# A change to a kernel

A Trainium2 kernel in raw Bass. Each change is traced through the code before it is run; then its result is given, and at the end why.

## The inputs

From the reference program:

~~~python
D_MODEL = 1024
BATCH = 1
SEQ = 256
DEPTH = 2
CHUNK = 64
D_MIX = D_MODEL
D_SSM = D_MIX // 2
SSM_GROUP_DIM = 16
SSM_GROUPS = D_SSM // SSM_GROUP_DIM
SSM_STATE = 64
D_ATTN = D_MIX - D_SSM
HEAD_DIM = 64
N_HEADS = D_ATTN // HEAD_DIM
N_KV_HEADS = 2
GQA_GROUP = N_HEADS // N_KV_HEADS
WINDOW = 128
WINDOW_CHUNKS = WINDOW // CHUNK
D_IN = D_SSM + D_ATTN + 2 * N_KV_HEADS * HEAD_DIM
D_FF = 2816
N_EXPERTS = 8
TOP_K = 2
D_FF_EXPERT = 3584
MOE_BLOCK = 128
N_DENSE = (DEPTH + 1) // 2
N_MOE = DEPTH // 2
RMS_EPS = 1e-6
NEG_INF = -1e30
kernel_name = "hybrid_s5_swa_sink_moe_adaln_trunk"
~~~

The reference program's inputs, by name, type and shape:

~~~text
x: float32 [1, 256, 1024]
c: float32 [1, 1024]
norm_mix_g: float32 [2, 1024]
norm_ffn_g: float32 [2, 1024]
w_ada: float32 [2, 1024, 6144]
b_ada: float32 [2, 6144]
w_in: float32 [2, 1024, 1280]
ssm_lam_re: float32 [2, 32, 64]
ssm_lam_im: float32 [2, 32, 64]
ssm_b_re: float32 [2, 32, 64, 16]
ssm_b_im: float32 [2, 32, 64, 16]
ssm_c_re: float32 [2, 32, 16, 64]
ssm_c_im: float32 [2, 32, 16, 64]
ssm_d: float32 [2, 512]
ssm_log_step: float32 [2, 32]
ssm_w_glu: float32 [2, 512, 512]
attn_sinks: float32 [2, 8]
out_norm_ssm_g: float32 [2, 512]
out_norm_attn_g: float32 [2, 512]
w_out: float32 [2, 1024, 1024]
ffn_w_gate: float32 [1, 1024, 2816]
ffn_w_up: float32 [1, 1024, 2816]
ffn_w_down: float32 [1, 2816, 1024]
moe_w_router: float32 [1, 1024, 8]
moe_w_gate: float32 [1, 8, 1024, 3584]
moe_w_up: float32 [1, 8, 1024, 3584]
moe_w_down: float32 [1, 8, 3584, 1024]
final_norm_g: float32 [1024]
~~~

## The kernel

This version passes the check below. Parts that the changes do not touch are left out, as marked.

~~~python
import math
from contextlib import ExitStack
import concourse.bass as bass
from concourse import mybir
F32 = mybir.dt.float32
F32R = mybir.dt.float32r
I32 = mybir.dt.int32
ALU = mybir.AluOpType
ACT = mybir.ActivationFunctionType
AX = mybir.AxisListType.X
P = 128
D = 1024
KC = D // P
T = 256
TT = T // P
DEPTH = 2
D_SSM, GROUP, STATE = 512, 16, 64
UT = D_SSM // P
PAIRS = (D_SSM // GROUP) * STATE // P
GT = P // GROUP
HD, HEADS, KVH = 64, 8, 2
HPK = HEADS // KVH
CH = 64
NCH = T // CH
D_FF = 2816
FT = D_FF // P
E, F_E = 8, 3584
FE_T = F_E // P
FG = F_E // 512
CAP = P
JOBS = E * (T // CAP)
EPS = 1e-6
NEG = -1e30
TWO_PI_HI = 6.28125
TWO_PI_MID = math.floor((2 * math.pi - TWO_PI_HI) * 2 ** 21) / 2 ** 21
TWO_PI_LO = 2 * math.pi - TWO_PI_HI - TWO_PI_MID
ROUND = 1.5 * 2.0 ** 23
SLOTS = 7
UNIT = 1024
SPLITS = 4
PER_JOB = 4 * FG + FE_T // 2
UPJ = 2 * PER_JOB
PRM = {}
# ... lines 44 to 48 left out
N_PRM = _at
CST = {}
# ... lines 51 to 54 left out
N_CST = _at
SH_M, SC_M, G_M, SH_F, SC_F, G_F = range(6)
def build(nc, x, small, prm, bc, cst, w_ada, b_ada, w_in, w_glu, w_out, w_gate, w_up, w_down,
          moe_gate, moe_up, moe_down, final_g, out):
    with ExitStack() as ctx:
        sem = lambda name: ctx.enter_context(nc.semaphore(name))
        at = [(nc.sbuf_base + 63) // 64 * 64]
        def place(name, shape, dt=F32, offset=None):
            size = 4
            for n in shape[1:]:
                size *= n
            if offset is None:
                offset = at[0]
                at[0] += (size + 63) // 64 * 64
            return nc.alloc_sbuf_tensor_at(name, shape, dt, offset=offset)
        def region(nbytes):
            start = at[0]
            at[0] += nbytes
            return start
        ring = place("ring", [P, SLOTS, 2048])
        r_split = region(4 * 8192)
# ... lines 76 to 150 left out
        mod_acc = place("mod_acc", [P, 3, 512], offset=r_acc)
        mod_diag = place("mod_diag", [P, 4, P], offset=r_acc + 4096)
        lg = place("lg", [P, TT, E])
        top = place("top", [P, TT, 8])
        idx = place("idx", [P, TT, 8], mybir.dt.uint32)
        idx_f = place("idx_f", [P, TT, 8])
        g1 = place("g1", [P, TT])
        g2 = place("g2", [P, TT])
        oh1 = place("oh1", [P, TT, E])
        oh2 = place("oh2", [P, TT, E])
        chosen = place("chosen", [P, TT, JOBS + 1])
        rank = place("rank", [P, TT, JOBS + 1])
        gate_of = place("gate_of", [P, TT, JOBS + 1])
        over_f = place("over_f", [P, 1])
        over = place("over", [P, 1], I32)
        assert at[0] <= nc.sbuf_usable_end, at[0]
        ps = ctx.enter_context(nc.psum_tensor("ps", [P, 8, 512], F32))
        Y_BANK = (6, 1)
        def mod_bank(m):
            if m < 10:
                return (0, 1, 6, 7)[m] if m < 4 else 0
            return m % 2 if m < 10 + len(GU_MODS) else 2 + m % 2
        def const(name):
            a, b = CST[name]
            return k_st[:, a:b]
        def par(l, name):
            a, b = PRM[name]
            return prms[:, l, a:b]
        ident, ones = const("ident"), const("ones")
        mask_ch = const("mask_ch")
        mask_st = const("mask_st").rearrange("p (a g) -> p a g", g=GT)
        c_col = smalls[:, 0:KC]
        w_router = smalls[:, KC:KC + KC * E].rearrange("p (k e) -> p k e", e=E)
        loaded = [sem(f"slot{i}_loaded") for i in range(SLOTS)]
        c_in, params_in, const_in, x_in, bc_in, gbias_in, fg_in, stored = (
            sem(n) for n in ("c_in", "params_in", "const_in", "x_in", "bc_in", "gbias_in", "fg_in", "stored"))
        c_silu, c_spread = sem("c_silu"), sem("c_spread")
        mod_psum, mod_taken, mod_summed, mod_mix, mod_ffn = (
            sem(n) for n in ("mod_psum", "mod_taken", "mod_summed", "mod_mix", "mod_ffn"))
        x_updated, squares, variance, deviation, normed = (
            sem(n) for n in ("x_updated", "squares", "variance", "deviation", "normed"))
        turned, hT_dve, hT_act = sem("turned"), sem("hT_dve"), sem("hT_act")
        projected, proj_out = sem("projected"), sem("proj_out")
        sv_step, sv_angle, sv_trig, sv_ready = (sem(n) for n in ("sv_step", "sv_angle", "sv_trig", "sv_ready"))
        table0, table0_sin, table0_cos, table1 = (sem(n) for n in ("table0", "table0_sin", "table0_cos", "table1"))
        bcs_read, matrices, bu_psum, bu_used, scanned, rotated = (
            sem(n) for n in ("bcs_read", "matrices", "bu_psum", "bu_used", "scanned", "rotated"))
        y_psum, y_skip, y_gelu = sem("y_psum"), sem("y_skip"), sem("y_gelu")
        glu_psum, glu_sig, ssm_sq, attn_sq, ss_psum = (
            sem(n) for n in ("glu_psum", "glu_sig", "ssm_sq", "attn_sq", "ss_psum"))
        kz_zero = sem("kz_zero")
        scores, shifted, exps, probs, probs_T, pT_act, pv_psum = (
            sem(n) for n in ("scores", "shifted", "exps", "probs", "probs_T", "pT_act", "pv_psum"))
        head_var, head_dev, head_ready = sem("head_var"), sem("head_dev"), sem("head_ready")
        out_psum, hT_high, hT_split, gu_silu, gu_out, a_high, a_split, down_psum = (
            sem(n) for n in ("out_psum", "hT_high", "hT_split", "gu_silu", "gu_out", "a_high", "a_split", "down_psum"))
        logits, diff, diff_e, picked, rank_psum, routed = (
            sem(n) for n in ("logits", "diff", "diff_e", "picked", "rank_psum", "routed"))
        e_high, e_low, e_free = sem("e_high"), sem("e_low"), sem("e_free")
        e_silu, e_prod, e_turned, eT_high, eT_ready = (
            sem(n) for n in ("e_silu", "e_prod", "e_turned", "eT_high", "eT_ready"))
        sel_made, sel_turned, selT_ready, gathered, hg_mod, hg_high, hg_ready = (
            sem(n) for n in ("sel_made", "sel_turned", "selT_ready", "gathered", "hg_mod", "hg_high", "hg_ready"))
        zeroed, y_out, scattered, last_scattered, added = (
            sem(n) for n in ("zeroed", "y_out", "scattered", "last_scattered", "added"))
        dve_step, dve_job, act_step, pool_step = (
            sem(n) for n in ("dve_step", "dve_job", "act_step", "pool_step"))
        def chain(eng, s):
            done = [0]
            def link(ins):
                done[0] += 1
                ins.then_inc(s, 1)
                eng.wait_ge(s, done[0])
            return link
        stream = []
        def cols(w, k0, kn, c0, cn):
            return w.rearrange("(k p) n -> p k n", p=P)[:, k0:k0 + kn, c0:c0 + cn]
        ON_DVE = [(0, cg) for cg in range(5, 12)] + [(1, cg) for cg in range(12)]
        MODS = [(0, cg) for cg in range(12)] + [(1, cg) for cg in range(12)]
        def of_dve(l, cg):
            return KC - 2 if l == 0 and cg < 10 else KC
        def stream_mod(l, cg):
            for half in range(2):
                if (l, cg) in ON_DVE and (half == 0 or of_dve(l, cg) == KC):
                    used = (mod_summed, ON_DVE.index((l, cg)) + 1)
                else:
                    used = (mod_psum, MODS.index((l, cg)) + 1)
                stream.append((cols(w_ada[l], 4 * half, 4, 512 * cg, 512), (4, 512), used))
            at_mod[l, cg] = len(stream) - 2
        UNITS = [("u", 0), ("u", 1), ("u", 2), ("u", 3), ("q", 0), ("q", 1), ("q", 2), ("q", 3),
                 ("v", 0), ("k", 0), ("v", 1), ("v", 2)]
        def in_chunk(kind, which):
            c = {"u": 0, "q": 4, "k": 8, "v": 9}[kind] + (0 if kind == "v" else which)
            return c // 2, P * (c % 2)
        FFN_MODS = MODS[10:]
        GG = FT // 2
        GU_MODS = (0, 2, 3, 4, 6, 7, 8)
        DOWN_MODS = (0, 1, 2, 3, 4, 6, 7)
        at_mod, at_in, at_glu, at_out, at_gu, at_down = {}, {}, {}, {}, {}, {}
        for l in range(DEPTH):
            if l == 0:
                for cg in range(4):
                    stream_mod(0, cg)
            for i in range(5):
                at_in[l, i] = len(stream)
                last = max(n for n, (kind, which) in enumerate(UNITS) if in_chunk(kind, which)[0] == i)
                stream.append((cols(w_in[l], 0, KC, 256 * i, 256), (KC, 256), (projected, 12 * l + last + 1)))
                if l == 0:
                    for cg in ((), (4, 5), (6,), (7,), (8, 9))[i]:
                        stream_mod(0, cg)
            at_glu[l] = len(stream)
            stream.append((cols(w_glu[l], 0, UT, 0, D_SSM), (UT, D_SSM), (glu_psum, 4 * l + 4)))
            for n in range(4):
                at_out[l, n] = len(stream)
                stream.append((cols(w_out[l], 4 * (n // 2), 4, 512 * (n % 2), 512), (4, 512),
                               (out_psum, 5 * l + (1, 3, 5, 5)[n])))
            if l == 0:
                for g in range(GG):
                    at_gu[g] = len(stream)
                    for i, w in enumerate((w_gate, w_up)):
                        stream.append((cols(w[0], 0, KC, 256 * g, 256), (KC, 256), (e_low, 4 * g + 2 * i + 2)))
                    if g in GU_MODS:
                        stream_mod(*FFN_MODS[GU_MODS.index(g)])
                for n in range(GG):
                    at_down[n] = len(stream)
                    stream.append((cols(w_down[0], 2 * n, 2, 0, D), (2, D), (e_low, 4 * GG + 2 * n + 2)))
                    if n in DOWN_MODS:
                        stream_mod(*FFN_MODS[len(GU_MODS) + DOWN_MODS.index(n)])
        U0 = 6 * GG
        base = len(stream)
        def slot(n, shape):
            return ring[:, n % SLOTS, :].rearrange("p (a b) -> p a b", a=shape[0])
        def chunk(eng, n):
            eng.wait_ge(loaded[n % SLOTS], 16 * (n // SLOTS + 1))
            return slot(n, stream[n][1])
        assert PER_JOB % SLOTS == 0 and UPJ % SPLITS == 0 and 4 * GG % SPLITS == 0 and len(FFN_MODS) == len(GU_MODS) + len(DOWN_MODS)
        turns = PER_JOB // SLOTS
        def loaded_by(job, k):
            return 16 * ((base + k) // SLOTS + 1) + 16 * turns * job
        block = ctx.enter_context(nc.Block())
        @block.sync
        def _(sp):
            sp.dma_start(smalls[:], small).then_inc(c_in, 16)
            def load(n):
                src, shape, _ = stream[n]
                if n >= SLOTS:
                    s, v = stream[n - SLOTS][2]
                    sp.wait_ge(s, v)
                sp.dma_start(slot(n, shape), src).then_inc(loaded[n % SLOTS], 16)
            for n in range(base):
                load(n)
                if n == 3:
                    sp.dma_start(xs[:], x[0].rearrange("(t p) d -> p t d", p=P)).then_inc(x_in, 16)
            def load_job(job, expert, first=False):
                def expert_cols(w, k0, kn, c0, cn):
                    return w[bass.ds(expert, 1)].rearrange("a (k p) n -> p (a k) n", p=P)[:, k0:k0 + kn, c0:c0 + cn]
                for k in range(PER_JOB):
                    if k < 4 * FG:
                        w = (moe_gate, moe_up)[k // 2 % 2][0]
                        src, shape = expert_cols(w, 4 * (k % 2), 4, 512 * (k // 4), 512), (4, 512)
                    else:
                        src, shape = expert_cols(moe_down[0], 2 * (k - 4 * FG), 2, 0, D), (2, D)
                    if first and k < SLOTS:
                        sp.wait_ge(*stream[base + k - SLOTS][2])
                    else:
                        sp.wait_ge(e_low, U0 + UPJ * job + 2 * (k - SLOTS + 1))
                    sp.dma_start(slot(base + k, shape), src).then_inc(loaded[(base + k) % SLOTS], 16)
            load_job(0, 0, first=True)
            with sp.Fori(1, E) as job:
                load_job(job, job)
            sp.wait_ge(routed, 1)
            more = sp.value_load(over[0:1, 0:1], min_val=0, max_val=1)
            with sp.If(more > 0):
                with sp.Fori(E, JOBS) as job:
                    load_job(job, job - E)
            with sp.Else():
                sp.nop()
            for t in range(TT):
# ... lines 329 to 331 left out
        def double(ops, l, m, part, link, tmp):
# ... lines 333 to 337 left out
            if part == "cos":
                new, a, b, join = cos_t[:, :, n:2 * n], c0, s0, ALU.subtract
            else:
                new, a, b, join = sin_t[:, :, n:2 * n], s0, c0, ALU.add
            ops.tensor_tensor(new, a, cl, ALU.mult)
            link(ops.tensor_tensor(tt, b, sl, ALU.mult))
            return ops.tensor_tensor(new, new, tt, join)
        def first_columns(ops, l, link, levels, tmp):
            if 0 in levels:
                ops.memset(cos_t[:, :, 0:1], 1.0)
                link(ops.memset(sin_t[:, :, 0:1], 0.0))
            for m in levels:
                link(double(ops, l, m, "cos", link, tmp))
                ins = double(ops, l, m, "sin", link, tmp)
                if m < levels[-1]:
                    link(ins)
            return ins
        @block.gpsimd
        def _(pool):
            link = chain(pool, pool_step)
            def load_params(l):
                if l:
                    pool.wait_ge(e_free, SPLITS + 4 * GG)
                pool.dma_start(bcs[:], bc[l]).then_inc(bc_in, 16)
            def load_gate(dst, src, s):
                pool.dma_start(dst[:], src.partition_broadcast(P)).then_inc(s, 16)
# ... lines 364 to 416 left out
            make_matrices(0)
            load_gate(gate_m, b_ada[0, G_M * D:(G_M + 1) * D], gbias_in)
            load_gate(gate_f, b_ada[0, G_F * D:(G_F + 1) * D], gbias_in)
            pool.wait_ge(table0, 1)
            pool.wait_ge(matrices, 1)
# ... lines 422 to 426 left out
            pool.wait_ge(gbias_in, 32)
            load_gate(gate_m, b_ada[1, G_M * D:(G_M + 1) * D], gbias_in)
            pool.wait_ge(bu_used, 8)
            pool.wait_ge(out_psum, 5)
            pool.wait_ge(mod_psum, 9)
            pool.wait_ge(gbias_in, 48)
            load_gate(gate_f1, b_ada[1, G_F * D:(G_F + 1) * D], gbias_in)
            pool.wait_ge(turned, 8)
            first_columns(nc.gpsimd, 1, link, range(8), tab_t[1]).then_inc(table1, 1)
# ... lines 436 to 443 left out
        def _(act):
            link = chain(act, act_step)
            A = nc.scalar.activation
            def norm(n):
                for t in range(TT):
                    act.wait_ge(x_updated, 2 * (n - 1) + t + 1) if n else act.wait_ge(x_in, 16)
                    if n == 2:
                        act.wait_ge(table1, 1)
                    A(xn[:, t, :], xs[:, t, :], ACT.Square, accum_out=sq_sum[:, t:t + 1]).then_inc(squares, 1)
                    act.wait_ge(variance, 2 * n + t + 1)
                    A(rstd[:, t:t + 1], rstd[:, t:t + 1], ACT.Sqrt).then_inc(deviation, 1)
            def modulate(n):
                which = n % 2
                act.wait_ge((mod_mix, mod_ffn)[which], n // 2 + 1)
                act.wait_ge(turned, 4 * (n + 1))
                if which == 0:
                    act.wait_ge(bcs_read, n // 2 + 1)
                for kc in range(4, KC):
                    A(hT[:, kc, :], ps[:, 2 + kc // 2, 256 * (kc % 2):256 * (kc % 2) + 256], ACT.Identity,
                      bias=mod_s[:, which, kc:kc + 1], scale=mod_a[:, which, kc:kc + 1]).then_inc(hT_act, 1)
# ... lines 464 to 475 left out
            for l in range(DEPTH):
# ... lines 477 to 479 left out
                def gelu(u):
                    act.wait_ge(y_skip, 4 * l + u + 1)
                    A(yT[:, u, :], yT[:, u, :], ACT.Gelu_apprx_tanh).then_inc(y_gelu, 1)
                for n, (kind, which) in enumerate(UNITS):
# ... lines 484 to 488 left out
                    elif kind == "k":
                        act.wait_ge(kz_zero, l + 1)
                        link(nc.scalar.copy(kz[0:HD, 0, :], ps[0:HD, 7, 0:T]))
                        nc.scalar.copy(kz[HD:P, 1, :], ps[HD:P, 7, 0:T]).then_inc(proj_out, 1)
                    else:
                        nc.scalar.copy(vt[:, which, :], ps[:, 7, 0:P]).then_inc(proj_out, 1)
                    if n in (8, 10):
# ... lines 496 to 516 left out
                    def high(g, i):
                        src = chunk(act, at_gu[g] + i // 2)
                        act.wait_ge(e_free, 4 * g + i + 1)
                        nc.scalar.copy(w_hi[i][:], src[:, 4 * (i % 2):4 * (i % 2) + 4, :]).then_inc(e_high, 1)
# ... lines 521 to 523 left out
                if l == 0:
# ... lines 525 to 528 left out
                    def silu(g):
                        act.wait_ge(e_free, SPLITS + 4 * (g + 1))
                        if g:
                            act.wait_ge(gu_out, g)
                        A(sil[:], ps[:, 2 + 2 * (g % 2), :], ACT.Silu).then_inc(gu_silu, 1)
                    for g in range(GG):
                        for i in range(4):
                            if g or i >= 2:
                                high(g, i)
                        if g:
                            silu(g - 1)
                    silu(GG - 1)
                    for n in range(GG):
                        src = chunk(act, at_down[n])
                        for i in range(2):
                            u = 4 * GG + 2 * n + i
                            act.wait_ge(e_free, u + 1)
                            nc.scalar.copy(w_hi[u % SPLITS][:], src[:, i, :]).then_inc(e_high, 1)
                        act.wait_ge(gu_out, GG if n == 0 else n + 1)
                        if n >= 2:
                            act.wait_ge(e_free, SPLITS + 4 * GG + 2 * n - 2)
# ... lines 550 to 554 left out
            def gathered_high(job):
                for h in range(2):
                    act.wait_ge(hg_mod, 2 * job + h + 1)
                    nc.scalar.copy(hg_hi[:, 4 * h:4 * h + 4, :], hg[:, 4 * h:4 * h + 4, :]).then_inc(hg_high, 1)
            def products_out(job):
                act.wait_ge(e_free, U0 + UPJ * job + SPLITS)
                act.wait_ge(scattered, 2 * job)
                for h in range(2):
                    nc.scalar.copy(y_sb[:, 512 * h:512 * h + 512], ps[:, 6 + h, :]).then_inc(y_out, 1)
            def act_job(job, first=False):
                for k in range(PER_JOB):
# ... lines 566 to 579 left out
                    g = (k - 5) // 4
                    if (k - 5) % 4 == 0 and 0 <= g < FG:
                        act.wait_ge(e_free, U0 + UPJ * job + SPLITS + 2 * (4 * g + 4))
                        act.wait_ge(e_prod, FG * job + g)
                        A(e_sil[:], ps[:, g % 2, :], ACT.Silu).then_inc(e_silu, 1)
                    g = (k - 10) // 4
                    if (k - 10) % 4 == 0 and 0 <= g < FG:
                        act.wait_ge(e_turned, FG * job + g + 1)
                        nc.scalar.copy(eT_hi[:, 4 * g:4 * g + 4, :].rearrange("p f n -> p (f n)"),
# ... lines 589 to 602 left out
        def _(dve):
            link = chain(dve, dve_step)
            V = nc.vector
            TTo, TS, STT = V.tensor_tensor, V.tensor_scalar, V.scalar_tensor_tensor
            def norm_tile(n, t):
                one = slice(t, t + 1)
                dve.wait_ge(squares, 2 * n + t + 1)
                TS(rstd[:, one], sq_sum[:, one], 1.0 / D, EPS, ALU.mult, ALU.add).then_inc(variance, 1)
                dve.wait_ge(deviation, 2 * n + t + 1)
                link(V.reciprocal(rstd[:, one], rstd[:, one]))
                if n < 4:
                    TS(xn[:, t, :], xs[:, t, :], rstd[:, one], None, ALU.mult).then_inc(normed, 1)
                else:
                    dve.wait_ge(fg_in, 16)
                    STT(xn[:, t, :], xs[:, t, :], rstd[:, one], gate_m[:], ALU.mult, ALU.mult).then_inc(normed, 1)
            def norm(n):
                for t in range(TT):
                    norm_tile(n, t)
            def take(l, cg):
                m = MODS.index((l, cg))
                dve.wait_ge(mod_psum, m + 1)
                bank = ps[:, mod_bank(m), :]
                if cg // 2 in (G_M, G_F):
                    dve.wait_ge(gbias_in, 32 if l == 0 else 64)
                    dst = (gate_m if cg // 2 == G_M else (gate_f, gate_f1)[l])[:, 512 * (cg % 2):512 * (cg % 2) + 512]
                    ins = TTo(dst, dst, bank, ALU.add)
                else:
                    if m:
                        dve.wait_ge(mod_taken, m)
                    if (l, cg) in ON_DVE:
                        ins = V.tensor_copy(mod_raw[:, 4 * cg:4 * cg + 4], bank[:, 0:4])
                    for i in () if (l, cg) in ON_DVE else range(4):
                        ins = V.tensor_tensor_reduce(mod_diag[:, i, :], bank[:, P * i:P * i + P], ident, 1.0, 0.0,
                                                     ALU.mult, ALU.add, mod_raw[:, 4 * cg + i:4 * cg + i + 1])
                ins.then_inc(mod_taken, 1)
            def sum_mod(l, cg, ks):
                d = ON_DVE.index((l, cg))
                part = mod_acc[:, d % 3, :]
                for k in ks:
                    w = chunk(dve, at_mod[l, cg] + k // 4)[:, k % 4, :]
                    if k == 0:
                        if d >= 3:
                            dve.wait_ge(mod_psum, MODS.index(ON_DVE[d - 3]) + 1)
                        link(TS(part, w, c_act[:, 0:1], None, ALU.mult))
                    elif k < of_dve(l, cg) - 1:
                        link(STT(part, w, c_act[:, k:k + 1], part, ALU.mult, ALU.add))
                    else:
                        STT(part, w, c_act[:, k:k + 1], part, ALU.mult, ALU.add).then_inc(mod_summed, 1)
            def finish_mod(l, which):
                dve.wait_ge(mod_taken, 12 * l + (4 if which == 0 else 10))
                b = par(l, "b_ada").rearrange("p (m k) -> p m k", k=KC)
                raw = mod_raw[:].rearrange("p (m k) -> p m k", k=KC)
                shift, scale = (SH_M, SC_M) if which == 0 else (SH_F, SC_F)
                link(TTo(mod_s[:, which, :], raw[:, shift, :], b[:, shift, :], ALU.add))
                link(STT(mod_a[:, which, :], raw[:, scale, :], 1.0, b[:, scale, :], ALU.add, ALU.add))
                TTo(mod_a[:, which, :], mod_a[:, which, :], par(l, ("g_mix", "g_ffn")[which]),
                    ALU.mult).then_inc((mod_mix, mod_ffn)[which], 1)
                dve.wait_ge((mod_mix, mod_ffn)[which], l + 1)
            def modulate(n):
                which = n % 2
                dve.wait_ge(turned, 4 * n + 2)
                if which == 0:
                    dve.wait_ge(bcs_read, n // 2 + 1)
                for kc in range(4):
                    TS(hT[:, kc, :], ps[:, 2 + kc // 2, 256 * (kc % 2):256 * (kc % 2) + 256],
                       mod_a[:, which, kc:kc + 1], mod_s[:, which, kc:kc + 1], ALU.mult, ALU.add).then_inc(hT_dve, 1)
# ... lines 669 to 713 left out
            for l in range(DEPTH):
# ... lines 715 to 729 left out
                def skip(u):
                    dve.wait_ge(y_psum, 8 * l + 2 * u + 2)
                    d0 = PRM["d_skip"][0] + u
                    STT(yT[:, u, :], uT[:, u, :], prms[:, l, d0:d0 + 1], ps[:, Y_BANK[u % 2], 0:T],
                        ALU.mult, ALU.add).then_inc(y_skip, 1)
                for j in range(8):
# ... lines 736 to 759 left out
                    if l == 0:
                        if j in (2, 4, 6, 7):
                            take(0, {2: 4, 4: 5, 6: 6, 7: 7}[j])
                        if j in (0, 2, 4, 5, 6):
                            cg = (5, 0, 6, 0, 7, 8, 9)[j]
                            sum_mod(0, cg, range(of_dve(0, cg)))
                banks = lambda p0, p1, b: ps[p0:p1, b:b + 2, :].rearrange("p b (h n) -> p (b h) n", n=P)
                dve.wait_ge(scores, 2 * (l + 1))
# ... lines 768 to 774 left out
                for t in range(TT):
                    dve.wait_ge(rotated, 8 * l + 7 + t)
                    if t == 0:
                        V.memset(sc[0:HD, 0, :, CH:P], NEG)
                    for p0, p1, kn in ((0, HD, CH), (HD, P, P)) if t == 0 else ((0, P, P),):
                        ins = TTo(sc[p0:p1, t, :, 0:kn], banks(p0, p1, 2 + 2 * t)[:, :, 0:kn],
                                  s_max[p0:p1, t, :].unsqueeze(2).to_broadcast([p1 - p0, HEADS, kn]), ALU.subtract)
# ... lines 782 to 795 left out
                for u in range(UT):
                    g0 = PRM["g_ssm"][0] + u
                    ins = TS(yT[:, u, :], yT[:, u, :], prms[:, l, g0:g0 + 1], None, ALU.mult)
                ins.then_inc(ssm_sq, 1)
                if l == 0:
                    take(0, 8)
                    take(0, 9)
                    finish_mod(0, 1)
                dve.wait_ge(pv_psum, l + 1)
                for b in range(2):
                    src = ps[:, 6 + b, :].rearrange("p (c j n) -> p j c n", c=2, j=HPK)
                    dst = yT[:, UT:2 * UT, P * b:P * b + P].rearrange("p j (c n) -> p j c n", c=2)
                    ins = V.tensor_copy(dst, src)
                link(ins)
                dve.wait_ge(ss_psum, 2 * l + 1)
                TTo(sig[:], yT[:, UT:2 * UT, :], yT[:, UT:2 * UT, :], ALU.mult).then_inc(attn_sq, 1)
                dve.wait_ge(attn_sq, 2 * l + 1)
                for u in range(UT):
                    g0 = PRM["g_attn"][0] + u
                    ins = TS(yT[:, UT + u, :], yT[:, UT + u, :], prms[:, l, g0:g0 + 1], None, ALU.mult)
                ins.then_inc(attn_sq, 1)
                dve.wait_ge(ss_psum, 2 * (l + 1))
                TS(head_ss[:, 0:2], ps[:, 4, 0:2], 1.0 / D_SSM, EPS, ALU.mult, ALU.add)
                TS(head_ss[:, 2:4], ps[:, 5, 0:2], 1.0 / D_SSM, EPS, ALU.mult, ALU.add).then_inc(head_var, 1)
                dve.wait_ge(head_dev, l + 1)
                V.reciprocal(head_rs[:], head_rs[:]).then_inc(head_ready, 1)
                dve.wait_ge(head_ready, l + 1)
                def join(t, n, bank, rs):
                    part = slice(512 * n, 512 * n + 512)
                    link(STT(resid[:, n, :], ps[:, bank, :], head_rs[:, rs:rs + 1], gate_m[:, part],
                             ALU.mult, ALU.mult))
                    return TTo(xs[:, t, part], xs[:, t, part], resid[:, n, :], ALU.add)
                for n in range(2):
                    for t in range(TT):
                        dve.wait_ge(out_psum, 5 * l + (1, 1, 2, 3)[2 * n + t])
                        link(join(t, n, 2 * n + t, t))
                for t in range(TT):
                    dve.wait_ge(out_psum, 5 * l + 4 + t)
                    link(join(t, 0, 4 + 2 * t, 2 + t))
                    join(t, 1, 5 + 2 * t, 2 + t).then_inc(x_updated, 1)
                    norm_tile(2 * l + 1, t)
                if l == 0:
                    def low(g, i):
                        dve.wait_ge(e_high, 4 * g + i + 1)
                        part = ring[:, (at_gu[g] + i // 2) % SLOTS, UNIT * (i % 2):UNIT * (i % 2) + UNIT]
                        TTo(w_lo[i][:], part, w_hi[i][:].bitcast(F32), ALU.subtract).then_inc(e_low, 1)
                    low(0, 0)
                modulate(2 * l + 1)
                if l == 0:
                    low(0, 1)
                    for half in range(2):
                        dve.wait_ge(hT_high, half + 1)
                        part = slice(4 * half, 4 * half + 4)
                        TTo(hT_lo[:, part, :], hT[:, part, :], hT_hi[:, part, :].bitcast(F32),
                            ALU.subtract).then_inc(hT_split, 1)
                    def product(g):
                        dve.wait_ge(gu_silu, g + 1)
                        TTo(a_T[:, 2 * g:2 * g + 2, :].rearrange("p f n -> p (f n)"), sil[:],
                            ps[:, 3 + 2 * (g % 2), :], ALU.mult).then_inc(gu_out, 1)
                    for g in range(GG):
                        for i in range(4):
                            if g or i >= 2:
                                low(g, i)
                            if g - 1 in GU_MODS:
                                sum_mod(*FFN_MODS[GU_MODS.index(g - 1)], (2 * i, 2 * i + 1))
                            if i == 2 and g - 2 in GU_MODS:
                                take(*FFN_MODS[GU_MODS.index(g - 2)])
                        if g:
                            product(g - 1)
                    product(GG - 1)
                    for n in range(GG):
                        for i in range(2):
                            u = 4 * GG + 2 * n + i
                            dve.wait_ge(e_high, u + 1)
                            TTo(w_lo[u % SPLITS][:], ring[:, at_down[n] % SLOTS, UNIT * i:UNIT * i + UNIT],
                                w_hi[u % SPLITS][:].bitcast(F32), ALU.subtract).then_inc(e_low, 1)
                        dve.wait_ge(a_high, n + 1)
                        TTo(a_lo[:, n % 2], a_T[:, 2 * n:2 * n + 2, :], a_hi[:, n % 2].bitcast(F32),
                            ALU.subtract).then_inc(a_split, 1)
                        if n - 1 in DOWN_MODS:
                            sum_mod(*FFN_MODS[len(GU_MODS) + DOWN_MODS.index(n - 1)], range(KC))
                        if n - 3 in DOWN_MODS:
                            take(*FFN_MODS[len(GU_MODS) + DOWN_MODS.index(n - 3)])
                    finish_mod(1, 0)
                    finish_mod(1, 1)
                    for t in range(TT):
                        dve.wait_ge(*((down_psum, 1), (e_free, U0 + SPLITS))[t])
                        for n in range(2):
                            bank = (6, 7, 0, 1)[2 * t + n]
                            part = slice(512 * n, 512 * n + 512)
                            link(TTo(resid[:, n, :], ps[:, bank, :], gate_f[:, part], ALU.mult))
                            ins = TTo(xs[:, t, part], xs[:, t, part], resid[:, n, :], ALU.add)
                            if n == 0:
                                link(ins)
                        ins.then_inc(x_updated, 1)
                        if t == 0:
                            dve.wait_ge(table1, 1)
                        norm_tile(2, t)
            dve.wait_ge(logits, 1)
            link(V.tensor_copy(lg[:].rearrange("p t e -> p (t e)"), ps[:, 6, 0:TT * E]))
            for t in range(TT):
                link(V.max(top[:, t, :], lg[:, t, :]))
                link(V.max_index(idx[:, t, :], top[:, t, :], lg[:, t, :]))
            link(V.tensor_copy(idx_f[:], idx[:]))
            TTo(g2[:], top[:, :, 1], top[:, :, 0], ALU.subtract).then_inc(diff, 1)
            iota = const("iota")
            for t in range(TT):
                TS(oh1[:, t, :], iota[:, 0:E], idx_f[:, t, 0:1], None, ALU.is_equal)
                link(TS(oh2[:, t, :], iota[:, 0:E], idx_f[:, t, 1:2], None, ALU.is_equal))
            link(V.memset(gate_of[:, :, 0:1], 0.0))
            TTo(chosen[:, :, 0:E], oh1[:], oh2[:], ALU.add)
            TTo(chosen[:, :, E:2 * E], oh1[:], oh2[:], ALU.add)
            TTo(chosen[:, :, 2 * E:], oh1[:, :, 0:1], oh2[:, :, 0:1], ALU.add).then_inc(picked, 1)
            dve.wait_ge(diff_e, 1)
            link(TS(g1[:], g2[:], 1.0, None, ALU.add))
            link(V.reciprocal(g1[:], g1[:]))
            link(TTo(g2[:], g2[:], g1[:], ALU.mult))
            for t in range(TT):
                link(TS(oh1[:, t, :], oh1[:, t, :], g1[:, t:t + 1], None, ALU.mult))
                link(STT(gate_of[:, t, 1:E + 1], oh2[:, t, :], g2[:, t:t + 1], oh1[:, t, :], ALU.mult, ALU.add))
            link(V.tensor_copy(gate_of[:, :, E + 1:], gate_of[:, :, 1:E + 1]))
            dve.wait_ge(rank_psum, 1)
            r = ps[:, 7, 0:TT * E].rearrange("p (t e) -> p t e", t=TT)
            V.tensor_copy(rank[:, :, 0:E], r)
            TS(rank[:, :, E:2 * E], r, -float(CAP), None, ALU.add)
            V.tensor_copy(rank[:, :, 2 * E:], r[:, :, 0:1])
            link(V.tensor_reduce(over_f[:], ps[:, 7, 16:16 + E], AX, ALU.max))
            TS(over[:], over_f[:], float(CAP), None, ALU.is_gt).then_inc(routed, 1)
            dve.wait_ge(routed, 1)
            more = dve.value_load(over[0:1, 0:1], min_val=0, max_val=1)
            def choose(job):
                for t in range(TT):
                    TS(sel[:, t, :], iota, rank[:, t, bass.ds(job, 1)], chosen[:, t, bass.ds(job, 1)],
                       ALU.is_equal, ALU.mult).then_inc(sel_made, 1)
            def gathered_mod(job):
                for kc in range(KC):
                    if kc % 4 == 0:
                        dve.wait_ge(gathered, 2 * job + kc // 4 + 1)
                    TS(hg[:, kc, :], ps[:, 2 * (kc // 4), P * (kc % 4):P * (kc % 4) + P],
                       mod_a[:, 1, kc:kc + 1], mod_s[:, 1, kc:kc + 1], ALU.mult, ALU.add).then_inc(
                           hg_mod if kc % 4 == 3 else dve_job, 1)
            def gathered_low(job):
                for h in range(2):
                    dve.wait_ge(hg_high, 2 * job + h + 1)
                    TTo(hg_lo[:, 4 * h:4 * h + 4, :], hg[:, 4 * h:4 * h + 4, :],
                        hg_hi[:, 4 * h:4 * h + 4, :].bitcast(F32), ALU.subtract).then_inc(hg_ready, 1)
            def add_products(job):
                dve.wait_ge(added, 4 * job)
                for t in range(TT):
                    dve.wait_ge(scattered, 2 * job + t + 1)
                    for h in range(2):
                        part = slice(512 * h, 512 * h + 512)
                        STT(acc[:, t, part], ps[:, (4, 5, 1, 3)[2 * t + h], :], gate_of[:, t, bass.ds(job, 1)],
                            acc[:, t, part], ALU.mult, ALU.add).then_inc(added, 1)
            choose(0)
            def dve_one(job, first=False):
                for k in range(PER_JOB):
                    n = base + k
                    for u in (2 * k, 2 * k + 1):
                        dve.wait_ge(e_high, U0 + UPJ * job + u + 1)
                        TTo(w_lo[(U0 + u) % SPLITS][:], ring[:, n % SLOTS, UNIT * (u % 2):UNIT * (u % 2) + UNIT],
                            w_hi[(U0 + u) % SPLITS][:].bitcast(F32), ALU.subtract).then_inc(e_low, 1)
                    if k == 0 and first:
                        gathered_mod(0)
                        gathered_low(0)
# ... lines 961 to 966 left out
                    g = (k - 5) // 4
                    if (k - 5) % 4 == 0 and 0 <= g < FG:
                        dve.wait_ge(e_silu, FG * job + g + 1)
                        TTo(e_act[:, 512 * g:512 * g + 512], e_sil[:], ps[:, 2 + g % 2, :], ALU.mult).then_inc(e_prod, 1)
                    g = (k - 10) // 4
                    if (k - 10) % 4 == 0 and 0 <= g < FG:
                        dve.wait_ge(eT_high, FG * job + g + 1)
                        hi = eT_hi[:, 4 * g:4 * g + 4, :].rearrange("p f n -> p (f n)").bitcast(F32)
# ... lines 975 to 1005 left out
        def _(pe):
            M = nc.tensor.matmul
            def mod_wide(l, cg):
                m = MODS.index((l, cg))
                if m >= 4:
                    pe.wait_ge(mod_taken, m)
                for half in range(2):
                    w = chunk(pe, at_mod[l, cg] + half)
                    for k in range(4):
                        ins = M(ps[:, mod_bank(m), :], c_wide[:, 4 * half + k, :], w[:, k, :],
                                start=(half == 0 and k == 0), stop=(half == 1 and k == 3))
                ins.then_inc(mod_psum, 1)
            def mod_ones(l, cg):
                m, d = MODS.index((l, cg)), ON_DVE.index((l, cg))
                pe.wait_ge(mod_taken, m if m <= 10 else m - 1)
                pe.wait_ge(mod_summed, d + 1)
                part = mod_acc[:, d % 3, :]
                k0 = of_dve(l, cg)
                rest = [(k, chunk(pe, at_mod[l, cg] + 1)[:, k - 4, :]) for k in range(k0, KC)]
                if cg // 2 in (G_M, G_F):
                    ins = M(ps[:, mod_bank(m), :], ones, part, start=True, stop=not rest)
                    for k, w in rest:
                        ins = M(ps[:, mod_bank(m), :], c_wide[:, k, :], w, start=False, stop=(k == KC - 1))
                else:
                    for i in range(4):
                        c = slice(P * i, P * i + P)
# ... lines 1032 to 1036 left out
            def turn(n):
                for t in range(TT):
                    pe.wait_ge(normed, 2 * n + t + 1)
                    for kc in range(KC):
                        c0 = 256 * (kc % 2) + P * t
                        ins = nc.tensor.transpose(ps[:, 2 + kc // 2, c0:c0 + P], xn[:, t, P * kc:P * kc + P], ident)
                        if kc % 2 and t == TT - 1:
                            ins.then_inc(turned, 1)
            AS_READY = (0, 4, 1, 5, 2, 6, 3, 7)
            def wait_channels(n, kc):
                pe.wait_ge(hT_dve if kc < 4 else hT_act, 4 * n + kc % 4 + 1)
            pe.wait_ge(c_spread, 1)
            for cg in range(4):
                mod_wide(0, cg)
            pe.wait_ge(const_in, 16)
            for l in range(DEPTH):
                turn(2 * l)
                def project(n):
# ... lines 1055 to 1059 left out
                    for i, kc in enumerate(AS_READY):
                        if n == 0:
                            wait_channels(2 * l, kc)
                        if kind == "v":
                            ins = M(ps[:, 7, 0:P], hT[:, kc, CH * which:CH * which + P], w[:, kc, c0:c0 + P],
                                    start=(i == 0), stop=(i == KC - 1))
                        else:
                            ins = M(ps[:, 7, 0:T], w[:, kc, c0:c0 + P], hT[:, kc, :], start=(i == 0), stop=(i == KC - 1))
                    ins.then_inc(projected, 1)
                def drive(j):
                    pe.wait_ge(proj_out, 12 * l + UNITS.index(("u", j // 2)) + 1)
                    pe.wait_ge(matrices, l + 1)
                    if j >= 2:
                        pe.wait_ge(bu_used, 8 * l + j - 1)
                    for m, mat in ((0, b_re), (1, b_im)):
                        for q in range(2):
                            ins = M(ps[:, 2 + 2 * (j % 2) + m, T * q:T * q + T], mat[:, 2 * j + q, :], uT[:, j // 2, :],
                                    start=True, stop=True)
                    ins.then_inc(bu_psum, 1)
                def read_out(j):
                    pe.wait_ge(rotated, 8 * l + j + 1)
                    if j % 2 == 0 and j >= 4:
                        pe.wait_ge(y_skip, 4 * l + j // 2 - 1)
                    for q in range(2):
                        for mat, st in ((c_re, st_re[j % 2]), (c_im, st_im[j % 2])):
                            first = j % 2 == 0 and q == 0 and mat is c_re
                            ins = M(ps[:, Y_BANK[j // 2 % 2], 0:T], mat[:, 2 * j + q, :], st[:, q, :], start=first,
                                    stop=(j % 2 == 1 and q == 1 and mat is c_im))
                    ins.then_inc(y_psum, 1)
                def score():
                    pe.wait_ge(proj_out, 12 * l + UNITS.index(("k", 0)) + 1)
                    pe.wait_ge(bu_used, 8 * (l + 1))
                    for t in range(TT):
                        for h in range(KVH):
                            for j in range(HPK):
                                for c in (2 * t, 2 * t + 1):
                                    k0 = CH * max(c - 1, 0)
                                    kn = CH if c == 0 else P
                                    p0 = CH * (c % 2)
                                    ins = M(ps[p0:p0 + CH, 2 + 2 * t + h, P * j:P * j + kn], qT[:, j, CH * c:CH * c + CH],
# ... lines 1100 to 1107 left out
                for j in range(8):
                    if j + 2 < 8:
                        drive(j + 2)
                    project(4 + j)
                    if l == 0 and j == 0:
                        mod_wide(0, 4)
                    if l == 0 and j in (2, 4, 6):
                        mod_ones(0, 4 + j // 2)
                    if j == 6:
# ... lines 1117 to 1126 left out
                def project_out(n, t, bank):
                    w = chunk(pe, at_out[l, n])
                    for k in range(4):
                        ins = M(ps[:, bank, :], yT[:, 4 * (n // 2) + k, P * t:P * t + P], w[:, k, :],
                                start=(k == 0), stop=(k == 3))
                    return ins
                def sum_squares(bank):
                    for t in range(TT):
                        for k in range(UT):
                            ins = M(ps[:, bank, t:t + 1], sig[:, k, P * t:P * t + P], ones[:, 0:1],
                                    start=(k == 0), stop=(k == UT - 1))
                    ins.then_inc(ss_psum, 1)
# ... lines 1139 to 1179 left out
                if l == 0:
                    pe.sem_inc(e_free, SPLITS - 2)
                    for g in range(GG):
                        if g >= 2:
                            pe.wait_ge(gu_out, g - 1)
                        for i in range(4):
                            pe.wait_ge(e_low, 4 * g + i + 1)
                            if g == 0 and i < 2:
                                pe.wait_ge(hT_split, i + 1)
                            hi, lo = (v[i][:].rearrange("p (k n) -> p k n", k=4) for v in (w_hi, w_lo))
                            for kk in range(4):
                                kc = 4 * (i % 2) + kk
                                for f in range(2):
                                    o = ps[:, 2 + 2 * (g % 2) + i // 2, T * f:T * f + T]
                                    part = slice(P * f, P * f + P)
                                    M(o, hi[:, kk, part], hT_hi[:, kc, :], start=(kc == 0 and f == 0), stop=False,
                                      skip_group_check=True)
                                    M(o, hi[:, kk, part], hT_lo[:, kc, :], start=False, stop=False,
# ... lines 1198 to 1200 left out
                            ins.then_inc(e_free, 1)
                        if g - 1 in GU_MODS:
                            mod_ones(*FFN_MODS[GU_MODS.index(g - 1)])
                    pe.wait_ge(gu_out, GG)
                    pe.wait_ge(mod_taken, 10 + len(GU_MODS))
                    for n in range(GG):
                        pe.wait_ge(a_split, n + 1)
                        for k in range(2):
# ... lines 1209 to 1212 left out
                            for t in range(TT):
                                tokens = slice(P * t, P * t + P)
                                for h in range(2):
# ... lines 1216 to 1218 left out
                                    ins = M(bank, a_hi[:, n % 2, k, tokens], lo[:, part],
                                            start=False, stop=(f == FT - 1))
                                if f == FT - 1 and t == 0:
                                    ins.then_inc(down_psum, 1)
                            ins.then_inc(e_free, 1)
                        if n - 2 in DOWN_MODS:
                            mod_ones(*FFN_MODS[len(GU_MODS) + DOWN_MODS.index(n - 2)])
            for t in range(TT):
                for i, kc in enumerate(AS_READY):
# ... lines 1228 to 1240 left out
            def gather(job):
                pe.wait_ge(sel_made, TT * (job + 1))
                for kc in range(KC):
                    for t in range(TT):
                        ins = M(ps[:, 2 * (kc // 4), P * (kc % 4):P * (kc % 4) + P], xn[:, t, P * kc:P * kc + P],
                                sel[:, t, :], start=(t == 0), stop=(t == TT - 1))
                    if kc % 4 == 3:
                        ins.then_inc(gathered, 1)
            def scatter(job, done=scattered):
                pe.wait_ge(y_out, 2 * (job + 1))
                for t in range(TT):
                    for h in range(2):
                        ins = M(ps[:, (4, 5, 1, 3)[2 * t + h], :], selT[:, t, :], y_sb[:, 512 * h:512 * h + 512],
                                start=True, stop=True)
                    ins.then_inc(done, 1)
            gather(0)
            def pe_one(job):
                for k in range(PER_JOB):
                    if k < 2:
                        pe.wait_ge(hg_ready, 2 * job + k + 1)
                    if k < 4 * FG:
                        g, which, half = k // 4, k // 2 % 2, k % 2
                        bank = ps[:, 2 * which + g % 2, :]
                        if half == 0 and which == 0 and g == 1:
                            pe.wait_ge(added, 4 * (job + 1))
                        if half == 0 and which == 0 and g >= 2:
                            pe.wait_ge(e_prod, FG * job + g - 1)
                        for i in range(2):
# ... lines 1269 to 1277 left out
                            ins.then_inc(e_free, 1)
                    else:
                        for i in range(2):
                            u = 2 * k + i
# ... lines 1282 to 1301 left out
                    for g in range(FG):
                        if k == (4 * g + 7 if g < FG - 1 else 30):
                            pe.wait_ge(e_prod, FG * job + g + 1)
                            if g >= 2:
# ... lines 1306 to 1323 left out
def kernel(x, c, norm_mix_g, norm_ffn_g, w_ada, b_ada, w_in, ssm_lam_re, ssm_lam_im,
# ... lines 1325 to 1360 left out
    for name, a in (("x", x), ("small", small), ("prm", prm), ("bc", bc), ("cst", cst), ("w_ada", w_ada),
# ... lines 1362 to 1365 left out
        args.append(nc.dram_tensor(name + "_dram", arrays[name + "_dram"].shape, F32, kind="ExternalInput").ap())
    args.append(nc.dram_tensor("out_dram", (1, T, D), F32, kind="ExternalOutput").ap())
    build(nc, *args)
    r = run_bass_kernel_spmd(nc, [arrays], core_ids=[0])
    return r.results[0]["out_dram"]
~~~

## The check

Each version is built for the chip and then run in the instruction-level simulator with its race detector on. The run must end, and the outputs must be finite and agree with the reference within bounds. A version can fail by a data race, a semaphore race, a deadlock, NaN or inf, wrong values, a read of memory that it has not written, or a refusal by the build. The simulator fills memory that was never written with NaN and refuses most reads of bytes that still belong to an earlier tile.

## Change 1, to the kernel above

~~~diff
--- before.py
+++ after.py
@@ -228,7 +228,8 @@
         ON_DVE = [(0, cg) for cg in range(5, 12)] + [(1, cg) for cg in range(12)]
         MODS = [(0, cg) for cg in range(12)] + [(1, cg) for cg in range(12)]
         def of_dve(l, cg):
-            return KC - 2 if l == 0 and cg < 10 else KC
+            m = MODS.index((l, cg))
+            return KC - 2 if m < 10 else KC if m < 10 + len(GU_MODS) else KC - 1
         def stream_mod(l, cg):
             for half in range(2):
                 if (l, cg) in ON_DVE and (half == 0 or of_dve(l, cg) == KC):
@@ -244,8 +245,8 @@
             return c // 2, P * (c % 2)
         FFN_MODS = MODS[10:]
         GG = FT // 2
-        GU_MODS = (0, 2, 3, 4, 6, 7, 8)
-        DOWN_MODS = (0, 1, 2, 3, 4, 6, 7)
+        GU_MODS = (0, 1, 2, 3, 5, 6, 7, 8)
+        DOWN_MODS = (0, 1, 3, 4, 6, 7)
         at_mod, at_in, at_glu, at_out, at_gu, at_down = {}, {}, {}, {}, {}, {}
         for l in range(DEPTH):
             if l == 0:
~~~

### Trace

1. The diff.
 - Hunk 1, `of_dve`: the count of k-slices summed by DVE now depends on m. It is 6 for m<10, 8 for m in 10..17 and KC-1 = 7 for m in 18..23. It touches `stream_mod` uses, `sum_mod`, `mod_ones`, `mod_acc` and `mod_summed`.
 - Hunk 2, `GU_MODS` grows from 7 to 8 entries and `DOWN_MODS` shrinks from 7 to 6. It moves ring items, PSUM banks from `mod_bank`, and the `mod_taken` threshold.

2. Totals. 8 + 6 = 14 = len(MODS[10:]), so the assert holds. Every mod still adds two stream items, so `base` is unchanged. m=17, i.e. (1,5), moves from the down phase into gate/up.

3. Does m=17 collide in PSUM? `mod_bank` gives m%2 for m=10..17, so these use banks 0 and 1 while gate/up uses 2..5. Down products write 6, 7, 0, 1 only after `pe.wait_ge(mod_taken, 10 + len(GU_MODS))`, now 18. The last GU mod (g=8) is summed at g=9 and taken at g=10, i==2, inside GG=11. Both ends agree. m=18..23 go to banks 2 and 3, after `gu_out` reached 11, so the gate/up products there have been read.

4. Does m=17 get its bias? `take(1,5)` waits `gbias_in` 64. The fourth load, `gate_f1`, is issued after `out_psum` 5, `mod_psum` 9 and `gbias_in` 48, none of which needs the FFN. The value arrives; no cycle comes from it.

5. Ring in gate/up. Take g0 weights as items 0,1, mod0 as 2,3, g1 weights 4,5, mod1 6,7, g2 weights 8,9. Item 9 needs item 2 released, which is mod0's `mod_summed`, raised at g=1, i=3 from items 2 and 3 already loaded. Item 7 needs only item 0's `e_low`. The loads progress. `mod_ones` for m=11 waits `mod_taken` 10, already reached, and m=12 waits 11, supplied by `take` of m=10 at g=2, i==2, after PE finished g=1.

6. `sum_mod` in gate/up. Each i passes (2i, 2i+1), so k=0..7 in all, and `of_dve` is 8 for m=10..17. k=1..6 are linked and k=7 alone raises `mod_summed`. One increment per mod.

7. Down phase. n=1 calls `sum_mod(*FFN_MODS[8 + 0], range(KC))`, that is (1,6), m=18, d=7+6=13. `range(KC)` is 0..7, but `of_dve(1,6)` is now 7. Does the loop stop at k=6? The branches are `k == 0`, `elif k < of_dve(l, cg) - 1` (k<6) and `else`. k=1..5 are linked. k=6 takes `else`: `STT(part, ...).then_inc(mod_summed, 1)`, with no `eng.wait_ge`. k=7 also takes `else`: it reads and rewrites `part` and raises `mod_summed` again. The first-layer caller used `range(of_dve(0, cg))`; this call was left at `range(KC)`.

8. Is anything ordering k=6's write with k=7's read of `mod_acc[:, 1, :]`? Between them stands only `chunk(dve, at_mod + 1)`, a wait on the ring slot's `loaded`, already met for k=4..6. There is no wait on `mod_summed` or on `dve_step`. The Trainium skill's VectorE page says the DRAIN does not make a same-engine read-after-write safe and that AWS's compiler treats one as needing a semaphore. These are unordered accesses to SBUF on every schedule.

9. The same place across engines. `mod_summed` reads 13 before m=18; k=6 makes it 14 and k=7 makes it 15. `mod_ones` for m=18 waits `mod_summed` d+1 = 14, met by k=6, so PE may read `part` while k=7 rewrites it. For m=19, d=14 needs 15, already met before its sum starts. At PE's end of n=2 nothing in the printed waits ties it to that sum's last write. The increments all come from DVE.

10. Values. `rest` for m=18 is [(7, chunk)]. The gate branch (m=22,23) visibly adds slice 7 through `c_wide`, so it counts slice 7 twice if DVE's k=7 is included. The non-gate branch of `mod_ones` is partly left out. Whether `c_wide` still holds its data in the down phase rests on placements left out. Both would show later than the race.

11. Down ring. Half 1 is now released by `mod_psum`. With d0, m0a, m0b, d1, m1a, m1b, d2, d3, m3a, m3b, item 9 needs item 2, released after PE's n=2, which needs only item 6. No hang.

12. Weighing. Space, banks, biases and ring hold. The unlinked k=6/k=7 pair on `mod_acc` is met first, at n=1 of the down loop, on every schedule, ahead of the doubled slice in the values. The forecast is a data race.

Verdict before the run: it fails with a data race (chance of passing: 3 in 100).

### Result

The version failed with a data race.

~~~text
RaceCondition: Single-core race (core 0)
READ(mod_acc_130) without proper synchronization with prior op WRITE(mod_acc_130) which is DVE instruction #450, but this READ is only synchronized with DVE instructions through #449.
Prior Instruction I-3919 : DVE TensorScalarPtr wait:S[slot0_loaded]>=176 out=[dt.float32@mod_acc_130_set+512:[[1536, 128], [1, 512]]] in=[dt.float32@ring_49_set+1024:[[14336, 128], [1, 512]], dt.float32@c_act_58_set+6:[[8, 128], [1, 1]], dt.float32@mod_acc_130_set+512:[[1536, 128], [1, 512]]] op0=AluOpType.mult reverse0=False op1=AluOpType.add reverse1=False apply_transpose=False is_tensor_scalar_addr=False is_scalar_tensor_tensor=True is_tensor_tensor_scan=False negate_second_output=False  update:S[mod_summed]++1
Current Instruction I-3921 : DVE TensorScalarPtr wait:S[slot0_loaded]>=176 out=[dt.float32@mod_acc_130_set+512:[[1536, 128], [1, 512]]] in=[dt.float32@ring_49_set+1536:[[14336, 128], [1, 512]], dt.float32@c_act_58_set+7:[[8, 128], [1, 1]], dt.float32@mod_acc_130_set+512:[[1536, 128], [1, 512]]] op0=AluOpType.mult reverse0=False op1=AluOpType.add reverse1=False apply_transpose=False is_tensor_scalar_addr=False is_scalar_tensor_tensor=True is_tensor_tensor_scan=False negate_second_output=False  update:S[mod_summed]++1
~~~

## Trying a fix

Steps 7 and 8 found this: I-3919 is k=6 (`c_act` column 6, first `mod_summed`), I-3921 is k=7, reading `mod_acc` while DVE is synchronized through #449, not #450. The new `of_dve` line set it off; the down call must stop at that count.

~~~diff
--- before.py
+++ after.py
@@ -875,5 +875,6 @@
                             ALU.subtract).then_inc(a_split, 1)
                         if n - 1 in DOWN_MODS:
-                            sum_mod(*FFN_MODS[len(GU_MODS) + DOWN_MODS.index(n - 1)], range(KC))
+                            mod = FFN_MODS[len(GU_MODS) + DOWN_MODS.index(n - 1)]
+                            sum_mod(*mod, range(of_dve(*mod)))
                         if n - 3 in DOWN_MODS:
                             take(*FFN_MODS[len(GU_MODS) + DOWN_MODS.index(n - 3)])
~~~

With `range(7)`, k=1 to 5 stay linked and k=6 alone raises `mod_summed`, so each mod counts once and slice 7 goes only to PE. The gate/up pairs still match their count of 8. Ring releases still progress. The open risk is `c_wide`: its placement and possible reuse before the down phase are left out, so a hidden race or wrong values may surface there. A pass is somewhat more likely than not. Chance of passing: 62 in 100.

The patched version read memory that it had not written, or went out of bounds.

~~~text
RuntimeError: Attempt to read data for sbuf tensor c_wide_59 (id: 16) accessed memory that's potentially conflicting with
  - gate_f1_60 (line 69, 
~~~

### A second try, on top of the first

The first fault is gone: this run stops on a read of `c_wide_59` whose bytes conflict with `gate_f1_60`; the message is cut after line 69. Pool loads `gate_f1` after `mod_psum` 9 and `out_psum` 5, once layer 0's mixing is done, so `c_wide` is dead before the down phase. Once `of_dve` is 7 for m=18 to 23, `rest` in `mod_ones` holds slice 7. The gate branch reads `c_wide[:, k, :]`; m=18 takes the other branch, whose left-out lines likely read it too. A repair can supply the same c values from live bytes. DVE still reads `c_act` in this phase, so a broadcast view of it in `mod_ones`, under the same name, serves both branches without new space. `mod_wide` runs only for m=0 to 4 and keeps the tile.

~~~diff
--- before.py
+++ after.py
@@ -1018,6 +1018,8 @@
                                 start=(half == 0 and k == 0), stop=(half == 1 and k == 3))
                 ins.then_inc(mod_psum, 1)
-            def mod_ones(l, cg):
+            def mod_ones(l, cg, c_wide=c_wide):
                 m, d = MODS.index((l, cg)), ON_DVE.index((l, cg))
+                if m >= 10:
+                    c_wide = c_act[:, :].unsqueeze(2).to_broadcast([P, KC, P])
                 pe.wait_ge(mod_taken, m if m <= 10 else m - 1)
                 pe.wait_ge(mod_summed, d + 1)
~~~

From m=10 on, `mod_ones` no longer touches the reused bytes, and `mod_summed` puts PE after DVE's reads of `c_act`. Counts, banks and ring releases stay as they were. The remaining risks are a step of 0 in the stationary operand of the gate branch, which the build might refuse, and the left-out lines, which could differ from the shape assumed. The shadowed name covers most forms, so a pass is likelier than not. Chance of passing: 70 in 100.

The patched version passed the check.

The pass confirms both hunks together: one `mod_summed` per sum, and, in the printed gate branch, slice 7 from live `c_act` bytes. The first hunk alone did not pass, the second was not run alone, and the patched version was not run on a chip. The patch cures both faults, adds no waits and keeps the whole change. "whose left-out lines likely read it too" was a guess that the printed runs do not settle; the printed gate branch, at m=22 and 23, alone suffices for the second message.

## Why change 1 failed

The rule of the first fault is in the Trainium skill's VectorE page: DRAIN does not make a same-engine read-after-write safe without a semaphore. Its measured cases are other access shapes, so stale data for this exact pair on a chip is not established. Before the change `range(KC)` matched an `of_dve` of `KC` there, so only k = 7 took the unlinked branch.

The rule of the second fault is that a tile placed over another ends the life of the older one's data on the shared bytes once it is written. `c_wide` was safe because `rest` was empty from m = 10 on. The change made it non-empty after the load of `gate_f1`.

A chip would be harmed by the failing version anyway: for m = 22 and 23 DVE had already summed slice 7, and `mod_ones` added that slice once more, weighted by whatever the reused bytes held.

The trace in hindsight. The forecast of a data race was right, and steps 7 and 8 decided it.

Two claims of step 9 are false, though its counts of `mod_summed` hold. "PE may read `part` while k=7 rewrites it": PE reaches that `mod_ones` at n = 2, after `pe.wait_ge(a_split, 3)`, whose increment DVE issues after k = 7 on a FIFO queue. "nothing in the printed waits ties it": m = 19 is used at PE n = 3, after `a_split` 4, which DVE issues after that sum.

Step 12's "Space, banks, biases and ring hold" is false twice. For space, the second run shows that `gate_f1` has taken the bytes of `c_wide`, which the printed gate branch still reads. For the ring, in step 11's numbering, item 11 reuses the slot of item 4, the first half of (1,7), and waits for `mod_summed` 15. The surplus increment of (1,6) already gives 15, so once items 9 and 10 are issued nothing in the printed waits keeps that load behind DVE's reads of item 4.

Step 10 rightly saw that the gates take slice 7 twice, but the second share is not the same product, because the weights in `c_wide` are gone by then. Its doubt about `c_wide` proved right. What the non-gate branch reads stays open. In the patched version DVE stops at `of_dve`, and for the gates PE takes slice 7 once, from `c_act`.

To carry over. When a change alters the count at which a helper's loop switches from linked to final unlinked instructions, check every caller's range against that count. Check also that the other engine's share of the sum uses the same split, and that the operands of that share are still live in the phase where it now runs.
